# A change to a kernel

A Trainium2 kernel in Tile for eight cores. Each change is traced through the code before it is run; then its result is given, and at the end why.

## The inputs

From the reference program:

~~~python
D_MODEL = 1024
BATCH = 1
SEQ = 512
DEPTH = 2
GRID_W = 64
CTX_LEN = 256
FOUR_GROUPS = 4
FOUR_GROUP_W = D_MODEL // 16
FOUR_WIDTH = FOUR_GROUPS * FOUR_GROUP_W
RET_HEADS = 4
RET_HEAD_DIM = (3 * D_MODEL // 8) // 4
RET_WIDTH = RET_HEADS * RET_HEAD_DIM
NA_HEADS = 6
NA_HEAD_DIM = (3 * D_MODEL // 8) // 6
NA_WIDTH = NA_HEADS * NA_HEAD_DIM
PROJ_WIDTH = FOUR_WIDTH + 4 * RET_WIDTH + 3 * NA_WIDTH
SPLIT_IDX = (FOUR_WIDTH,
             FOUR_WIDTH + RET_WIDTH,
             FOUR_WIDTH + 2 * RET_WIDTH,
             FOUR_WIDTH + 3 * RET_WIDTH,
             FOUR_WIDTH + 4 * RET_WIDTH,
             FOUR_WIDTH + 4 * RET_WIDTH + NA_WIDTH,
             FOUR_WIDTH + 4 * RET_WIDTH + 2 * NA_WIDTH)
RET_CHUNK = 128
NA_WIN_ROWS = 8
NA_WIN_COLS = 16
NA_QBLOCK_COLS = 16
NA_KBLOCK_COLS = NA_QBLOCK_COLS + NA_WIN_COLS
D_FF = ((8 * D_MODEL // 3 + 255) // 256) * 256
ROPE_BASE = 10000.0
NORM_EPS = 1e-6
NEG_INF = -1e30
_drawn_inputs = setup_float32
def setup_float32(seed: int = 0) -> dict:
    key = jax.random.key(0)
    ks = jax.random.split(key, 20)
    nrm = lambda k, shape, s: jax.random.normal(k, shape, jnp.float32) * s
    gamma0 = 1.0 - 2.0 ** (-5.0 - np.arange(RET_HEADS))
    logit0 = jnp.asarray(np.log(gamma0 / (1.0 - gamma0)).astype(np.float32))
    return {
        "x": nrm(ks[0], (BATCH, SEQ, D_MODEL), 1.0),
        "c": nrm(ks[1], (BATCH, D_MODEL), 1.0),
        "ctx": nrm(ks[2], (BATCH, CTX_LEN, D_MODEL), 1.0),
        "c_ctx": nrm(ks[3], (D_MODEL,), 1.0),
        "w_ada": nrm(ks[4], (DEPTH, D_MODEL, 6 * D_MODEL), 0.5 * D_MODEL ** -0.5),
        "b_ada": nrm(ks[5], (DEPTH, 6 * D_MODEL), 0.01),
        "g_mix": 1.0 + nrm(ks[6], (DEPTH, D_MODEL), 0.05),
        "w_in": nrm(ks[7], (DEPTH, D_MODEL, PROJ_WIDTH), D_MODEL ** -0.5),
        "ret_decay_logit": logit0[None, None, :] + nrm(ks[8], (DEPTH, 2, RET_HEADS), 0.1),
        "ret_norm_g": 1.0 + nrm(ks[9], (DEPTH, RET_WIDTH), 0.05),
        "w_four": nrm(ks[10], (DEPTH, FOUR_WIDTH, FOUR_WIDTH), FOUR_WIDTH ** -0.5),
        "na_rpb": nrm(ks[11], (DEPTH, NA_HEADS, 2 * NA_WIN_ROWS - 1, 2 * NA_WIN_COLS - 1), 0.1),
        "w_out": nrm(ks[12], (DEPTH, D_MODEL, D_MODEL), D_MODEL ** -0.5),
        "g_ffn": 1.0 + nrm(ks[13], (DEPTH, D_MODEL), 0.05),
        "w1": nrm(ks[14], (DEPTH, D_MODEL, D_FF), D_MODEL ** -0.5),
        "w3": nrm(ks[15], (DEPTH, D_MODEL, D_FF), D_MODEL ** -0.5),
        "w2": nrm(ks[16], (DEPTH, D_FF, D_MODEL), D_FF ** -0.5),
        "g_final": 1.0 + nrm(ks[17], (D_MODEL,), 0.05),
    }
def setup_float32(seed=0):
    import zlib
    import numpy as np
    out = dict(_drawn_inputs(seed))
    spreads = {}
    factors = {'b_ada': 3.607, 'g_mix': 2.967, 'ret_norm_g': 6.584, 'na_rpb': 8.0, 'g_ffn': 6.245}
    for name, (base, spread) in spreads.items():
        noise = np.random.default_rng([zlib.crc32(name.encode()), seed]).standard_normal(out[name].shape)
        drawn = base * np.exp(spread * noise) if base else spread * noise
        out[name] = jnp.asarray(drawn.astype(out[name].dtype))
    for name, factor in factors.items():
        out[name] = (out[name] * factor).astype(out[name].dtype)
    return out
def setup_inputs():
    return {k: jnp.asarray(v).astype(jnp.bfloat16) for k, v in setup_float32(0).items()}
~~~

## The kernel

This version passes the check below.

~~~python
import numpy as np
import ml_dtypes
import concourse.bass as bass
from concourse import mybir
from concourse.expressions import s_assert_within, smax, smin
BF = mybir.dt.bfloat16
F32 = mybir.dt.float32
I32 = mybir.dt.int32
ACT = mybir.ActivationFunctionType
ALU = mybir.AluOpType
AX = mybir.AxisListType
G8 = [list(range(8))]
D = 1024
NEG = -1e30
EPS = 1e-6
KS = 96 ** -0.5
def input_shard_spec():
    c8 = ("core_a", "core_b", "hbm")
    return {
        "x": (None, None, c8),
        "ctx": (None, None, c8),
        "w_out": (None, None, c8),
        "w1": (None, None, c8),
        "w3": (None, None, c8),
        "w2": (None, c8, None),
        "g_mix": (None, c8),
        "g_ffn": (None, c8),
        "g_final": (c8,),
    }
def _tables():
    bf = ml_dtypes.bfloat16
    p = np.arange(128)
    ident = np.eye(128)
    tok = np.arange(512)
    nat = (tok % 8) * 64 + tok // 8
    row, col = nat // 64, nat % 64
    inv = 10000.0 ** (-np.arange(24) / 24.0)
    ar, ac = inv[:, None] * row[None], inv[:, None] * col[None]
    cos = np.zeros((128, 512)); sin = np.zeros((128, 512))
    cos[:96] = np.concatenate([np.cos(ar), np.cos(ar), np.cos(ac), np.cos(ac)])
    sin[:96] = np.concatenate([np.sin(ar), np.sin(ar), np.sin(ac), np.sin(ac)])
    perm = np.zeros((128, 128))
    for b in (0, 48):
        for i in range(24):
            perm[b + 24 + i, b + i] = -1.0
            perm[b + i, b + 24 + i] = 1.0
    w = np.arange(64)
    aw = 2 * np.pi * np.outer(w, w) / 64
    cw = np.zeros((128, 128))
    cw[:64, :64] = np.cos(aw); cw[:64, 64:] = -np.sin(aw)
    masks = []
    for j, c0 in ((0, 0), (1, 8), (3, 32)):
        cq = 16 * j + p // 8
        ws = np.clip(cq - 8, 0, 48)
        kc = c0 + np.arange(256) // 8
        masks.append((kc[None] >= ws[:, None]) & (kc[None] < ws[:, None] + 16))
    cb = np.concatenate([ident, perm, cw, cos, sin] + [np.where(m, 0.0, NEG) for m in masks], 1).astype(bf)
    nj = np.stack([nat[kb * 128 + p] for kb in range(4)], 1)
    lj = np.stack([p, p + 128], 1)
    m2 = np.stack([p < 64, p >= 64], 1)
    cf = np.concatenate([ident, nj, lj, m2], 1).astype(np.float32)
    def dft(n, pos):
        a = 2 * np.pi * ((pos[:, None] * pos[None]) % n) / n
        t = np.stack([np.cos(a), np.sin(a)], 1) / np.sqrt(n * 64.0)
        return np.ascontiguousarray(t.reshape(n // 128, 128, 2, n).transpose(1, 0, 2, 3)).astype(bf)
    return cb, cf, dft(512, nat), dft(256, np.arange(256))
def kernel(tc, ins, outs):
    nc = tc.nc
    pid = nc.partition_id()
    from contextlib import ExitStack
    es = ExitStack()
    with es:
        const = es.enter_context(tc.sbuf_pool(name="const", bufs=1))
        wp = es.enter_context(tc.sbuf_pool(name="wp", bufs=1))
        wk = es.enter_context(tc.sbuf_pool(name="wk", bufs=2))
        big = es.enter_context(tc.sbuf_pool(name="big", bufs=1))
        rxp = es.enter_context(tc.sbuf_pool(name="rxp", bufs=3))
        ps = es.enter_context(tc.psum_pool(name="ps", bufs=1))
        _body(tc, nc, ins, outs, pid, const, wp, wk, big, rxp, ps)
def _body(tc, nc, ins, outs, pid, const, wp, wk, big, rxp, ps):
    V, S, P, T = nc.vector, nc.scalar, nc.gpsimd, nc.tensor
    b4 = pid % 4
    isb = pid // 4
    bb = smax(pid, 4) - 4
    hs = bb + bb // 2
    qoff = smin(pid, 4) * 96 + isb * 1152 + hs * 64 + 256
    goff = smin(pid, 4) * 96 + bb * 64 + 1408 - isb * 1792
    qoff = s_assert_within(qoff, 256, 2048)[0]
    goff = s_assert_within(goff, 0, 1696)[0]
    hs = s_assert_within(hs, 0, 4)[0]
    cbn, cfn, dln, dcn = _tables()
    cb = const.tile([128, cbn.shape[1]], BF, name="cb")
    cf = const.tile([128, cfn.shape[1]], F32, name="cf")
    tdl = const.tile([128, 4, 2, 512], BF, name="tdl")
    tdc = const.tile([128, 2, 2, 256], BF, name="tdc")
    ident, perm, cw = cb[:, 0:128], cb[:, 128:256], cb[:, 256:384]
    cosT, sinT = cb[:, 384:896], cb[:, 896:1408]
    msk = lambda v: cb[:, 1408 + 256 * v:1664 + 256 * v]
    identf = cf[:, 0:128]
    nj = lambda kb: cf[:, 128 + kb:129 + kb]
    lj = lambda lb: cf[:, 132 + lb:133 + lb]
    hm = lambda h: cf[:, 134 + h:135 + h]
    onesb = const.tile([128, 128], BF, name="onesb")
    onesf = const.tile([128, 128], F32, name="onesf")
    V.memset(onesb[:], 1.0)
    V.memset(onesf[:], 1.0)
    prow = const.tile([14, 128], BF, name="prow")
    prow2 = const.tile([5, 128], BF, name="prow2")
    P.memset(prow2[:], 0.0)
    ld = nc.sync.dma_start
    la = nc.scalar.dma_start
    cbd = nc.inline_tensor(cbn, name="tab_cb")
    nc_cf = nc.inline_tensor(cfn, name="tab_cf")
    cv = const.tile([128, 2, 8], BF, name="cv")
    la(out=cv[:, 0, :], in_=ins["c"][0].rearrange("(p k) -> p k", k=8))
    la(out=cv[:, 1, :], in_=ins["c_ctx"][:].rearrange("(p k) -> p k", k=8))
    la(out=prow[0:12, :], in_=ins["b_ada"][:, :].rearrange("l (j n) -> (l j) n", j=6)[:, bass.ds(pid * 128, 128)])
    la(out=prow[12:14, :], in_=ins["g_mix"][:, :])
    wada = [wp.tile([128, 8, 6, 128], BF, name=f"wada{l}", tag="wada") for l in range(2)]
    def load_ada(l, j0, j1):
        src = ins["w_ada"][l].rearrange("(p k) (j n) -> p k j n", k=8, j=6)
        return [ld(out=wada[l][:, :, j, :], in_=src[:, :, j, bass.ds(pid * 128, 128)]) for j in range(j0, j1)]
    load_ada(0, 0, 2)
    xin = const.tile([128, 6, 128], BF, name="xin")
    ld(out=xin[:, 0:2, :], in_=ins["ctx"][0].rearrange("(t p) f -> p t f", p=128))
    ld(out=xin[:, 2:6, :], in_=ins["x"][0].rearrange("(t p) f -> p t f", p=128))
    csil = const.tile([128, 8, 2], BF, name="csil")
    cth = const.tile([128, 2, 8], F32, name="cth")
    S.activation(cth[:], cv[:], ACT.Tanh, scale=0.5)
    V.tensor_scalar(cth[:], cth[:], 0.5, 0.5, ALU.mult, ALU.add)
    V.tensor_tensor(csil[:], cth[:].rearrange("p v k -> p k v"), cv[:].rearrange("p v k -> p k v"), ALU.mult)
    la(out=cb[:, 0:128], in_=cbd[:, 0:128])
    la(out=cf[:, 128:], in_=nc_cf[:, 128:])
    dk = const.tile([128, 4], BF, name="dk")
    ld(out=dk[:].rearrange("p (l d) -> p l d", l=2),
       in_=ins["ret_decay_logit"][:, :, bass.ds(b4, 1)].rearrange("l d o -> o l d").broadcast_to([128, 2, 2]))
    ld(out=cf[:, 0:128], in_=nc_cf[:, 0:128])
    win = [wp.tile([128, 8, 4, 128], BF, name=f"win{l}", tag="win") for l in range(2)]
    wo = [wp.tile([128, 8, 128], BF, name=f"wo{l}") for l in range(2)]
    woh = [wp.tile([128, 2, 128], BF, name=f"woh{l}") for l in range(2)]
    wtop = [wp.tile([128, 2, 128], BF, name=f"wtop{l}") for l in range(2)]
    wf = [wp.tile([128, 2, 256], BF, name=f"wf{l}") for l in range(2)]
    w1 = [wp.tile([128, 8, 352], BF, name=f"w1{l}", tag="w1") for l in range(2)]
    w3 = [wp.tile([128, 8, 352], BF, name=f"w3{l}", tag="w3") for l in range(2)]
    w2 = [wp.tile([128, 3, 1024], BF, name=f"w2{l}", tag="w2") for l in range(2)]
    for l in range(2):
        P.memset(wo[l][64:128, 0:4, :], 0.0)
        P.memset(woh[l][:], 0.0)
    FULL, HALF = [0, 2, 3, 5], [1, 4]
    def load_win(l):
        v = ins["w_in"][l].rearrange("(k p) c -> p k c", p=128)
        r = [ld(out=win[l][:, :, j, :], in_=v[:, :, bass.ds(qoff + 384 * j, 128)]) for j in range(3)]
        return r + [ld(out=win[l][:, :, 3, :], in_=v[:, :, bass.ds(goff, 128)])]
    def load_wo(l):
        w = ins["w_out"][l]
        r = [ld(out=wo[l][0:96, 0:4, :], in_=w[256:640, :].rearrange("(h p) c -> p h c", p=96))]
        for i in range(4):
            r.append(ld(out=wo[l][0:64, 4 + i, :], in_=w[640 + 64 * FULL[i]:704 + 64 * FULL[i], :]))
        for i in range(2):
            r.append(ld(out=woh[l][0:64, i, :], in_=w[640 + 64 * HALF[i]:704 + 64 * HALF[i], :]))
        r.append(ld(out=wtop[l][:], in_=w[0:256, :].rearrange("(t p) c -> p t c", p=128)))
        r.append(ld(out=wf[l][:], in_=ins["w_four"][l].rearrange("(t p) c -> p t c", p=128)))
        return r
    erow = const.tile([128, 2, 2, 288], BF, name="erow")
    zer = const.tile([128, 288], BF, name="zer")
    P.memset(zer[:], 0.0)
    rown = nc.dram_tensor("rpbown", [2, 2, 15, 32], BF)
    rscr = [nc.dram_tensor(f"rpbscr{i}", [128, 288], BF) for i in range(4)]
    def rpb_spread():
        for i in range(4):
            ld(out=bass.AP(rscr[i], 1, [[2305, 16], [288, 8], [1, 256]]),
               in_=bass.AP(rown, i * 480 + 7 * 32, [[0, 16], [-32, 8], [1, 256]]))
    def rpb_fetch():
        for i in range(4):
            ld(out=erow[:, i // 2, i % 2, :], in_=rscr[i][:, :])
    load_win(0)
    ld(out=prow2[0:2, :], in_=ins["g_ffn"][:, :])
    ld(out=prow2[2:3, :], in_=ins["g_final"][:].unsqueeze(0))
    ld(out=prow2[3:5, 0:96], in_=ins["ret_norm_g"][:, bass.ds(b4 * 96, 96)])
    ld(out=rown[:, :, :, 31:32], in_=zer[0:60, 0:1])
    for l in range(2):
        ld(out=rown[l, :, :, 0:31], in_=ins["na_rpb"][l][bass.ds(hs, 2), :, :])
    for i in range(4):
        ld(out=rscr[i][:, :], in_=zer[:])
    rpb_spread()
    rpb_fetch()
    dep = mybir.DependencyInfo(mybir.DependencyClass.Sync, mybir.DependencyReason.DATA)
    def load_ffn(l, kk):
        v1, v3 = [ins[n][l].rearrange("(k p) c -> p k c", p=128) for n in ("w1", "w3")]
        q = [ld(out=w1[l][:, k:k + kk, :], in_=v1[:, k:k + kk, :]) for k in range(0, 8, kk)]
        q += [ld(out=w3[l][:, k:k + kk, :], in_=v3[:, k:k + kk, :]) for k in range(0, 8, kk)]
        q += [ld(out=w2[l][:, t, :], in_=ins["w2"][l][t * 128:(t + 1) * 128, :]) for t in range(2)]
        return q + [ld(out=w2[l][0:96, 2, :], in_=ins["w2"][l][256:352, :])]
    def pace(q, gate, n):
        for i, x in enumerate(q):
            tc.add_manual_dep(x.ins, (gate if i < n else q[i - n]).ins.name, dep, reason="pace")
    def late_loads(gate):
        q = [ld(out=cb[:, 128:], in_=cbd[:, 128:])]
        q.append(ld(out=tdc[:], in_=nc.inline_tensor(dcn, name="tab_dc")[:, :, :, :]))
        q += load_wo(0)
        q.append(ld(out=tdl[:], in_=nc.inline_tensor(dln, name="tab_dl")[:, :, :, :]))
        q += load_ada(0, 2, 6)
        q += load_ffn(0, 8)
        pace(q, gate, len(q))
    def paced_loads(gate):
        q = []
        hk = [slice(0, 4), slice(4, 8)]
        va = ins["w_ada"][1].rearrange("(p k) (j n) -> p k j n", k=8, j=6)
        vi = ins["w_in"][1].rearrange("(k p) c -> p k c", p=128)
        def ada_(*js):
            for j in js:
                for k in hk:
                    q.append(ld(out=wada[1][:, k, j, :], in_=va[:, k, j, bass.ds(pid * 128, 128)]))
        ada_(0, 1, 4, 5)
        for j in range(4):
            for k in hk:
                q.append(ld(out=win[1][:, k, j, :], in_=vi[:, k, bass.ds(goff if j == 3 else qoff + 384 * j, 128)]))
        ada_(2, 3)
        q.extend(load_wo(1))
        pace(q, gate, 2)
    lnk = const.tile([128, 1], F32, name="lnk")
    P.memset(lnk[:], float(np.log(KS)))
    rowp = const.tile([128, 512], F32, name="rowp")
    delta = const.tile([128, 1280], F32, name="delta")
    P.iota(rowp[:], [[1, 64], [64, 8]], base=0, channel_multiplier=0, allow_small_or_imprecise_dtypes=True)
    P.iota(delta[:, 0:896], [[1, 112], [64, 8]], base=-48, channel_multiplier=0, allow_small_or_imprecise_dtypes=True)
    P.iota(delta[:, 896:1280], [[1, 384]], base=-128, channel_multiplier=-1, allow_small_or_imprecise_dtypes=True)
    P.tensor_scalar(delta[:, 0:896], delta[:, 0:896], nj(0), None, ALU.subtract)
    Bp = [big.tile([128, 2, 3, 256], BF, name=f"Bp{l}") for l in range(2)]
    junk = const.tile([128, 1], F32, name="junk")
    def table(f, src):
        S.activation(junk[:], src, f)
    def mm(name="mm"):
        return ps.tile([128, 512], F32, name="pmm", tag="mm", bufs=3)
    def po():
        return ps.tile([128, 512], F32, name="pso", tag="o", bufs=3)
    def pt(dt=F32):
        n = 512 if dt == F32 else 1024
        return ps.tile([128, n], dt, name="pst", tag="t", bufs=2)
    mhalf = const.tile([128, 2], F32, name="mhalf")
    P.memset(mhalf[:], -0.5)
    def rsqrt(out, in_):
        P.tensor_tensor(out, in_, mhalf[:], ALU.pow)
    def rsqrt_v(out, x):
        y, a, t, m = [wk.tile([128, 2], I32 if i == 0 else F32, name=f"rq{i}", bufs=3)[:] for i in range(4)]
        V.tensor_scalar(y, x.bitcast(I32), -0.5, 1597463007.0, ALU.mult, ALU.add)
        yf = y.bitcast(F32)
        V.tensor_tensor(a, yf, yf, ALU.mult)
        V.tensor_scalar(m, yf, 0.375, None, ALU.mult)
        V.tensor_tensor(t, a, x, ALU.mult)
        V.scalar_tensor_tensor(a, t, -10.0 / 3.0, t, ALU.add, ALU.mult)
        V.scalar_tensor_tensor(out, a, 5.0, m, ALU.add, ALU.mult)
    trig = []
    def exchange(*xs):
        with tc.collective(replica_groups=G8, shared_outs=[x[1] for x in xs], sems=len(xs)) as cc:
            inc = []
            for (kind, dst, src, _), r in zip(xs, cc.sems):
                kw = {"repeat": "R p f -> S p R f"} if kind == "g" else {"rearrange": "R p S f -> S p R f"}
                inc.append(cc.remote_dma_broadcast_einops(dst, src, remote_sem=r, **kw))
                trig.append(cc.last_trigger)
            for (kind, dst, src, _), r, i in zip(xs, cc.sems, inc):
                cc.wait_inc(r, i, acquire=[dst])
        return [x[3] for x in xs]
    pp = const.tile([128, 24], F32, name="pp")
    tp = pt(BF)
    T.transpose(tp[:, 0:14], prow[:], ident[0:14, 0:14])
    V.tensor_copy(pp[:, 0:12], tp[:, 0:12])
    V.tensor_scalar(pp[:, 12:14], tp[:, 12:14], 32.0, None, ALU.mult)
    ada = [const.tile([128, 6, 2], F32, name=f"ada{l}") for l in range(2)]
    gsm = [const.tile([128, 2], F32, name=f"gsm{l}") for l in range(2)]
    gsf = [const.tile([128, 2], F32, name=f"gsf{l}") for l in range(2)]
    def do_ada(l, j0, j1):
        p = pt()
        for j in range(j0, j1):
            for k in range(8):
                T.matmul(p[:, 2 * j:2 * j + 2], lhsT=wada[l][:, k, j, :], rhs=csil[:, k, :], start=k == 0, stop=k == 7)
        for j in range(j0, j1):
            V.tensor_scalar(ada[l][:, j, :], p[:, 2 * j:2 * j + 2], pp[:, 6 * l + j:6 * l + j + 1], None, ALU.add)
        for (j, gs, gi) in ((1, gsm[l], 12 + l), (4, gsf[l], 14 + l)):
            if j0 <= j < j1:
                V.tensor_scalar(gs[:], ada[l][:, j, :], 1.0, pp[:, gi:gi + 1], ALU.add, ALU.mult)
    do_ada(0, 0, 2)
    xr = const.tile([128, 768], F32, name="xr")
    tx = pt(BF)
    for t in range(6):
        T.transpose(tx[:, t * 128:(t + 1) * 128], xin[:, t, :], ident)
    V.tensor_copy(xr[:, 0:256], tx[:, 0:256])
    for t in range(4):
        cp = V.tensor_copy if t < 2 else S.copy
        cp(xr[:, 256:768].rearrange("p (c r) -> p r c", r=8)[:, 2 * t:2 * t + 2, :],
                      tx[:, 256 + t * 128:384 + t * 128].rearrange("p (r c) -> p r c", r=2))
    CH = [(0, 1), (256, 0), (512, 0)]
    def warm(n, src=None):
        src = pays[2][:].bitcast(BF) if src is None else src
        w = pt()
        for i in range(n):
            T.matmul(w[:, 0:256], lhsT=onesb[:], rhs=src[:, 0:256], start=i == 0, stop=i == n - 1)
    def new_pay():
        return wk.tile([128, 131], F32, name="pay", bufs=3)
    last = []
    def prep_x(c, gs, sh, payf):
        c0, v = CH[c]
        x = xr[:, c0:c0 + 256]
        pay = payf[:].bitcast(BF)
        sq = wk.tile([128, 256], BF, name="sq")
        S.activation(sq[:], x, ACT.Square)
        V.tensor_scalar(pay[:, 0:256], x, gs[:, v:v + 1], None, ALU.mult)
        V.tensor_copy(pay[:, 256:258], sh)
        p = pt()
        for t in range(2):
            T.matmul(p[:, t:t + 1], lhsT=sq[:, t * 128:(t + 1) * 128], rhs=onesb[:, 0:1], start=True, stop=True)
        last.append(V.tensor_scalar(payf[:, 129:131], p[:, 0:2], D * EPS / 8, None, ALU.add))
    def xX(payf):
        rx = rxp.tile([128, 8, 131], F32, name="rx", bufs=4)
        return "g", rx[:], payf[:], rx
    def xM(c):
        rm = rxp.tile([128, 8, 384], BF, name="rm", bufs=2)
        return "g", rm[:], mixp[c][:], rm
    def xA(snd):
        rr = rxp.tile([128, 8, 256], BF, name="rr", bufs=2)
        return "a", rr[:], snd[:], rr
    def send_x(c, gs, sh):
        payf = new_pay()
        prep_x(c, gs, sh, payf)
        return exchange(xX(payf))[0]
    evac, mark, hold = [], [None], [None]
    def held(x):
        if hold[0] is not None:
            tc.add_manual_dep(x.ins, hold[0].ins.name, dep, reason="order")
        return x
    def stats(rxf, rsq=None, after=None):
        ss = wk.tile([128, 2], F32, name="ss")
        r = V.tensor_reduce(ss[:], rxf[:, :, 129:131].rearrange("p r t -> p t r"), AX.X, ALU.add)
        if after is not None:
            tc.add_manual_dep(r.ins, after.ins.name, dep, reason="order")
        rs = wk.tile([128, 2], F32, name="rs", bufs=4)
        (rsq or rsqrt)(rs[:], ss[:])
        dg = wk.tile([128, 256], F32, name="dg")
        for t in range(2):
            V.tensor_scalar(dg[:, t * 128:(t + 1) * 128], identf, rs[:, t:t + 1], None, ALU.mult)
        return rs, dg
    def spread(dg):
        p = pt()
        T.matmul(p[:, 0:256], lhsT=onesf[:], rhs=dg[:], start=True, stop=True)
        rb = wk.tile([128, 256], F32, name="rb", bufs=3)
        S.copy(rb[:], p[:, 0:256])
        return rb
    pays = [new_pay() for c in range(3)]
    for c in range(3):
        prep_x(c, gsm[0], ada[0][:, 0, :], pays[c])
    rx1 = exchange(*[xX(p) for p in pays])
    late_loads(trig[2])
    lgt = const.tile([128, 4], F32, name="lgt")
    nlg = const.tile([128, 4], F32, name="nlg")
    ksid = const.tile([128, 128], BF, name="ksid")
    tmp4 = const.tile([128, 4], F32, name="tmp4")
    lg4 = const.tile([128, 12], F32, name="lg4")
    EL = [big.tile([128, 1280 if l == 0 else 896], BF, name=f"EL{l}") for l in range(2)]
    Dx = [big.tile([128, 2, 512], BF, name=f"Dx{l}") for l in range(2)]
    def params():
        tp2 = pt(BF)
        T.transpose(tp2[:, 0:5], prow2[:], ident[0:5, 0:5])
        V.tensor_scalar(pp[:, 14:17], tp2[:, 0:3], 32.0, None, ALU.mult)
        V.tensor_scalar(pp[:, 17:19], tp2[:, 3:5], 0.5 * 96 ** 0.5, None, ALU.mult)
    def log_gamma():
        e, t, t2, q = tmp4, lg4[:, 0:4], lg4[:, 4:8], lg4[:, 8:12]
        V.tensor_scalar(e[:], dk[:], -1.0, None, ALU.mult)
        V.tensor_tensor(e[:], e[:], dk[:], ALU.min)
        S.activation(e[:], e[:], ACT.Exp)
        V.tensor_scalar(t, e[:], 2.0, None, ALU.add)
        V.reciprocal(t, t)
        V.tensor_tensor(t, t, e[:], ALU.mult)
        V.tensor_tensor(t2, t, t, ALU.mult)
        V.tensor_scalar(q, t2, 1.0 / 13, None, ALU.mult)
        for c in (11, 9, 7, 5, 3):
            V.scalar_tensor_tensor(q, q, 1.0 / c, t2, ALU.add, ALU.mult)
        V.scalar_tensor_tensor(q, q, 1.0, t, ALU.add, ALU.mult)
        V.tensor_scalar(lgt[:], dk[:], 0.0, None, ALU.min)
        V.scalar_tensor_tensor(lgt[:], q, -2.0, lgt[:], ALU.mult, ALU.add)
        V.tensor_scalar(nlg[:], lgt[:], -1.0, None, ALU.mult)
        V.tensor_scalar(ksid[:], ident, KS, None, ALU.mult)
    dsc = const.tile([2, 2, 6], F32, name="dsc")
    def decay_cols():
        for l in range(2):
            d = dsc[:, l, :]
            P.tensor_scalar(d[:, 4:5], lgt[0:2, 2 * l:2 * l + 1], identf[0:2, 0:1], None, ALU.mult)
            P.tensor_scalar(d[:, 5:6], lgt[0:2, 2 * l + 1:2 * l + 2], identf[0:2, 1:2], None, ALU.mult)
            P.tensor_tensor(d[:, 0:1], d[:, 4:5], d[:, 5:6], ALU.subtract)
            P.tensor_scalar(d[:, 1:2], d[:, 5:6], 512.0, None, ALU.mult)
            P.tensor_tensor(d[:, 2:3], d[:, 5:6], d[:, 4:5], ALU.subtract)
            P.tensor_scalar(d[:, 3:4], d[:, 4:5], 256.0, float(np.log(KS)), ALU.mult, ALU.add)
    a2s = [const.tile([128, 896], F32, name=f"da2{l}") for l in range(2)]
    def decay_ctx():
        a2 = wk.tile([128, 384], F32, name="da2", bufs=1)
        i = V.tensor_scalar(a2[:], delta[:, 896:1280], nlg[:, 1:2], None, ALU.mult)
        tc.add_manual_dep(i.ins, last[2].ins.name, dep, reason="order")
        V.scalar_tensor_tensor(a2[:], delta[:, 896:1280], lgt[:, 0:1], a2[:], ALU.mult, ALU.min)
        S.activation(EL[0][:, 896:1280], a2[:], ACT.Exp, bias=lnk[:])
        V.tensor_tensor(EL[0][:, 1024:1152], EL[0][:, 1024:1152], ksid[:], ALU.add)
    def decay_a(l):
        a2 = a2s[l]
        S.activation(a2[:], delta[:, 0:896], ACT.Copy, scale=nlg[:, 2 * l + 1:2 * l + 2])
        V.scalar_tensor_tensor(a2[:], delta[:, 0:896], lgt[:, 2 * l:2 * l + 1], a2[:], ALU.mult, ALU.min)
    def decay_b(l):
        er = wk.tile([2, 512], BF, name="de1", bufs=1)
        kk = wk.tile([2, 256], BF, name="de2", bufs=1)
        d = dsc[:, l, :]
        S.activation(er[:], rowp[0:2, :], ACT.Exp, bias=d[:, 1:2], scale=d[:, 0:1])
        S.activation(kk[:], delta[0:2, 1024:1280], ACT.Exp, bias=d[:, 3:4], scale=d[:, 2:3])
        S.activation(EL[l][:, 0:896], a2s[l][:], ACT.Exp, bias=lnk[:])
        P.tensor_tensor(EL[l][:, 384:512], EL[l][:, 384:512], ksid[:], ALU.add)
        for lb in range(2):
            p = po()
            T.matmul(p[:], lhsT=kk[:, lb * 128:(lb + 1) * 128], rhs=er[:], start=True, stop=True)
            V.tensor_copy(Dx[l][:, lb, :], p[:])
    def bias(l):
        for h in range(2):
            for v, off in ((0, 0), (1, -8), (2, -16)):
                e = erow[:, l, h, off + 16:off + 272].rearrange("p (r t) -> p t r", r=8)
                P.tensor_tensor(Bp[l][:, h, v, :].rearrange("p (t r) -> p t r", r=8), e,
                                msk(v).rearrange("p (t r) -> p t r", r=8), ALU.add)
    def fold(l):
        wft = wk.tile([128, 2, 256], BF, name="wft")
        tq = pt(BF)
        for i in range(2):
            for j in range(2):
                T.transpose(tq[:, (j * 2 + i) * 128:(j * 2 + i + 1) * 128], wf[l][:, i, j * 128:(j + 1) * 128], ident)
        V.tensor_copy(wft[:].rearrange("p j i -> p (j i)"), tq[:, 0:512])
        pf = mm()
        for g in range(4):
            for j in range(2):
                T.matmul(pf[64:128, g * 128:(g + 1) * 128], lhsT=wft[:, j, g * 64:(g + 1) * 64], rhs=wtop[l][:, j, :],
                         start=j == 0, stop=j == 1)
        V.tensor_copy(wo[l][64:128, 4:8, :].rearrange("p g c -> p (g c)"), pf[64:128, :])
    qT = big.tile([128, 768], BF, name="qT")
    kT = big.tile([128, 768], BF, name="kT")
    gT = big.tile([128, 768], BF, name="gT")
    vt = big.tile([128, 6, 130], BF, name="vt")
    P.memset(vt[:, :, 0:1], 0.0)
    P.memset(vt[:, :, 129:130], 0.0)
    mixp = [big.tile([128, 384], BF, name=f"mixp{c}") for c in range(3)]
    for c in range(3):
        P.memset(mixp[c][:], 0.0)
    bcol = [const.tile([128, 4, 2], F32, name=f"bcol{l}") for l in range(2)]
    vb = [const.tile([128, 2, 128], F32, name=f"vb{l}") for l in range(2)]
    dests = {0: qT, 1: kT, 3: gT}
    def inproj(l, c, rx, done):
        c0, v = CH[c]
        rs, dg = stats(rx, rsqrt_v if l == 0 else None, evac[-1] if l == 0 and c else None)
        rx = rx[:].bitcast(BF)
        js = [1] if (l == 1 and c == 0) else [1, 0, 3]
        pj = {}
        def group(j):
            n = 256 if j in done else 258
            p = pj[j] = mm()
            for k in range(8):
                T.matmul(p[:, 0:n], lhsT=win[l][:, k, j, :], rhs=rx[:, k, 0:n], start=k == 0, stop=k == 7)
            if j not in done:
                done.add(j)
                S.copy(bcol[l][:, j, :], p[:, 256:258])
        for j in js[:2]:
            group(j)
        rb = spread(dg)
        for j in js:
            if j not in pj:
                group(j)
            t = wk.tile([128, 256], F32, name="ipt")
            evac.append(V.tensor_tensor(t[:], pj[j][:, 0:256], rb[:], ALU.mult))
            S.activation(dests[j][:, c0:c0 + 256], t[:], ACT.Identity, bias=bcol[l][:, j, v:v + 1])
        if c == 0:
            p = mm()
            for vv in range(2):
                for k in range(8):
                    T.matmul(p[:, vv * 128:(vv + 1) * 128], lhsT=rx[:, k, 256 + vv:257 + vv].broadcast_to([128, 128]),
                             rhs=win[l][:, k, 2, :], start=k == 0, stop=k == 7)
            V.tensor_copy(vb[l][:].rearrange("p a b -> p (a b)"), p[:, 0:256])
        for t in range(2):
            p = mm()
            for k in range(8):
                T.matmul(p[:, 0:128], lhsT=rx[:, k, t * 128:(t + 1) * 128], rhs=win[l][:, k, 2, :], start=k == 0, stop=k == 7)
            mark[0] = V.scalar_tensor_tensor(vt[:, c0 // 128 + t, 1:129], p[:, 0:128], rs[:, t:t + 1], vb[l][:, v, :], ALU.mult, ALU.add)
    def rope(c):
        c0, q0 = c * 256, (c - 1) * 256
        for src, dst in ((kT, kr), (qT, qr)):
            p = po()
            held(T.matmul(p[0:96, 0:256], lhsT=perm[0:96, 0:96], rhs=src[0:96, c0:c0 + 256], start=True, stop=True))
            a = wk.tile([128, 256], BF, name="ra")
            b = wk.tile([128, 256], BF, name="rb2")
            held(V.tensor_tensor(a[0:96, :], src[0:96, c0:c0 + 256], cosT[0:96, q0:q0 + 256], ALU.mult))
            V.tensor_tensor(b[0:96, :], p[0:96, 0:256], sinT[0:96, q0:q0 + 256], ALU.mult)
            V.tensor_tensor(dst[0:96, q0:q0 + 256], a[0:96, :], b[0:96, :], ALU.add)
    qr = big.tile([128, 512], BF, name="qr")
    kr = big.tile([128, 512], BF, name="kr")
    def mixtiles():
        return {"W": wk.tile([128, 1536], BF, name="mW"), "sg": wk.tile([128, 256], BF, name="sg", bufs=3),
                "sm": wk.tile([128, 4], F32, name="msm", bufs=3), "on": wk.tile([128, 192], BF, name="mon", bufs=3)}
    def ret1(l, c, X):
        c0 = c * 256
        W = X["W"][:].rearrange("p (k f) -> p k f", f=256)
        if c:
            u = slice((c - 1) * 256, c * 256)
            keys = [(kT[0:96, lb * 128:(lb + 1) * 128], Dx[l][:, lb, u], lb) for lb in range(2)]
            keys += [(kr[0:96, kb * 128:(kb + 1) * 128], EL[l][:, 384 - 128 * kb + (c - 1) * 256:640 - 128 * kb + (c - 1) * 256], 2 + kb) for kb in range(4)]
            qq = qr[0:96, u]
        else:
            keys = [(kT[0:96, lb * 128:(lb + 1) * 128], EL[l][:, 1024 - 128 * lb:1280 - 128 * lb], lb) for lb in range(2)]
            qq = qT[0:96, 0:256]
        th = wk.tile([128, 256], BF, name="sgt")
        held(S.activation(th[0:96, :], gT[0:96, c0:c0 + 256], ACT.Tanh, scale=0.5))
        for n in range(0, len(keys), 2):
            p = po()
            i = keys[n][2]
            for m in range(2):
                held(T.matmul(p[:, m * 256:(m + 1) * 256], lhsT=keys[n + m][0], rhs=qq, start=True, stop=True))
            for m in range(2):
                V.tensor_tensor(W[:, i + m, :], p[:, m * 256:(m + 1) * 256], keys[n + m][1], ALU.mult)
        V.scalar_tensor_tensor(X["sg"][0:96, :], th[0:96, :], 1.0, gT[0:96, c0:c0 + 256], ALU.add, ALU.mult)
    def ret2(l, c, X):
        W = X["W"][:].rearrange("p (k f) -> p k f", f=256)
        nk = 6 if c else 2
        ss, rs = X["sm"][:, 0:2], X["sm"][:, 2:4]
        o = po()
        for t in range(2):
            for i in range(nk):
                T.matmul(o[:, t * 96:(t + 1) * 96], lhsT=W[:, i, t * 128:(t + 1) * 128], rhs=vt[:, i, 1:97],
                         start=i == 0, stop=i == nk - 1)
            j = wk.tile([128, 96], BF, name="rjunk")
            S.activation(j[:], o[:, t * 96:(t + 1) * 96], ACT.Square, accum_out=ss[:, t:t + 1])
        (V if c else P).tensor_scalar(ss, ss, 96 * EPS, None, ALU.add)
        (rsqrt_v if c else rsqrt)(rs, ss)
        for t in range(2):
            S.activation(X["on"][:, t * 96:(t + 1) * 96], o[:, t * 96:(t + 1) * 96], ACT.Copy, scale=rs[:, t:t + 1])
    def ret3(l, c, X):
        tq = pt(BF)
        for t in range(2):
            T.transpose(tq[0:96, t * 128:(t + 1) * 128], X["on"][:, t * 96:(t + 1) * 96], ident)
        V.scalar_tensor_tensor(mixp[c][0:96, 0:256], tq[0:96, 0:256],
                               pp[0:96, 17 + l:18 + l], X["sg"][0:96, :], ALU.mult, ALU.mult)
    PC = {0: [(2, 0, 128, 0), (3, 0, 128, 128)], 1: [(3, 0, 128, 64), (2, 64, 128, 0), (4, 0, 64, 192)],
          2: [(4, 0, 128, 64), (3, 64, 128, 0), (5, 0, 64, 192)], 3: [(4, 0, 128, 0), (5, 0, 128, 128)]}
    WS = {0: 0, 1: 64, 2: 192, 3: 256}
    qz = big.tile([128, 2, 768], BF, name="qz")
    def qsplit(c):
        for h in range(2):
            held(V.tensor_scalar(qz[:, h, c * 256:(c + 1) * 256], qT[:, c * 256:(c + 1) * 256], hm(h), 0.125, ALU.mult, ALU.mult))
    vx = big.tile([128, 2, 130], BF, name="vx")
    def vmix():
        for b in range(2):
            P.tensor_copy(vx[64:128, b, :], vt[64:128, 2 + b, :])
            P.tensor_copy(vx[0:64, b, :], vt[0:64, 4 + b, :])
    def units(c, par):
        return [(u, h, jj, 2 * (c - 1) + jj) for u, (h, jj) in enumerate(((par, 0), (par, 1), (1 - par, par)))]
    def pcs(c, j):
        if not c:
            return [(lb, 0, 128, lb * 128) for lb in range(2)]
        r = list(PC[j])
        r[1:1] = [(lb, 0, 128, 256 + lb * 128) for lb in range(2)]
        return r
    def na1(l, c, par, X):
        n = 256 if c else 0
        for u, h, jj, j in units(c, par):
            q = qz[:, h, c * 256 + jj * 128:c * 256 + (jj + 1) * 128]
            p = po()
            if c:
                var = {0: 0, 1: 1, 2: 1, 3: 2}[j]
                T.matmul(p[:, 0:256], lhsT=q, rhs=kT[:, 256 + WS[j]:512 + WS[j]], start=True, stop=False)
                T.matmul(p[:, 0:256], lhsT=ident, rhs=Bp[l][:, h, var, :], start=False, stop=True)
            T.matmul(p[:, n:n + 256], lhsT=q, rhs=kT[:, 0:256], start=True, stop=True)
            m = wk.tile([128, 1], F32, name="nm", bufs=3)
            V.tensor_reduce(m[:], p[:, 0:n + 256], AX.X, ALU.max, negate=True)
            S.activation(X["W"][:, u * 512:u * 512 + n + 256], p[:, 0:n + 256], ACT.Exp, bias=m[:], accum_out=X["sm"][:, u:u + 1])
    def na2(l, c, par, X, mid=()):
        n = 256 if c else 0
        o = po()
        rc = wk.tile([128, 4], F32, name="nrc")
        for u, h, jj, j in units(c, par):
            pieces = pcs(c, j)
            tq = pt(BF)
            for i, (vi, r0, r1, w) in enumerate(pieces):
                i = min(i, 3)
                T.transpose(tq[r0:r1, i * 128:(i + 1) * 128], X["W"][:, u * 512 + w:u * 512 + w + r1 - r0], ident)
            pT = wk.tile([128, 512], BF, name="npT", bufs=3)
            cp = S.copy if u == 1 else V.tensor_copy
            cp(pT[:, 0:n + 256], tq[:, 0:n + 256])
            vo = 1 + 64 * h
            if u < len(mid):
                mid[u]()
            np_ = min(len(pieces), 4)
            for i in range(np_):
                vv = vx[:, j - 1, vo:vo + 64] if pieces[i][1] else vt[:, pieces[i][0], vo:vo + 64]
                T.matmul(o[:, u * 64:(u + 1) * 64], lhsT=pT[:, i * 128:(i + 1) * 128], rhs=vv, start=i == 0, stop=i == np_ - 1)
            V.reciprocal(rc[:, u:u + 1], X["sm"][:, u:u + 1])
            V.tensor_scalar(X["on"][:, u * 64:(u + 1) * 64], o[:, u * 64:(u + 1) * 64], rc[:, u:u + 1], None, ALU.mult)
    def na3(l, c, par, X):
        tq = pt(BF)
        for u in range(3):
            T.transpose(tq[0:64, u * 128:(u + 1) * 128], X["on"][:, u * 64:(u + 1) * 64], ident)
        S.copy(mixp[c][0:64, 0:384], tq[0:64, 0:384])
    xc = big.tile([128, 6, 128], BF, name="xc")
    def four_a(c):
        p = po()
        for t in range(2):
            held(T.matmul(p[:, t * 128:(t + 1) * 128], lhsT=gT[:, c * 256 + t * 128:c * 256 + (t + 1) * 128], rhs=cw, start=True, stop=True))
        V.tensor_copy(xc[:, 2 * c:2 * c + 2, :].rearrange("p t f -> p (t f)"), p[:, 0:256])
    def four_b(c):
        for f in four_parts(c, 1):
            f()
    def four_parts(c, n):
        o = []
        ts = [(t, s) for t in range(4 if c else 2) for s in range(2)]
        def part(i):
            if i == 0:
                o.append(po())
            m = len(ts) // n
            for t, s in ts[i * m:(i + 1) * m]:
                tab = tdl[:, t, s, (c - 1) * 256:c * 256] if c else tdc[:, t, s, :]
                T.matmul(o[0][64:128, 0:256], lhsT=xc[:, (2 if c else 0) + t, s * 64:(s + 1) * 64], rhs=tab,
                         start=(t, s) == ts[0], stop=(t, s) == ts[-1])
            if i == n - 1:
                S.copy(mixp[c][64:128, 0:256], o[0][64:128, 0:256])
        return [lambda i=i: part(i) for i in range(n)]
    def arms(fa, fb):
        with tc.If(pid < 4) as cmp:
            fa()
        with cmp.Else():
            with tc.If(pid % 2 < 1) as cmp2:
                fb(0)
            with cmp2.Else():
                fb(1)
    def outproj(l, c, rm, payf):
        c0, v = CH[c]
        p = mm()
        for k in range(8):
            T.matmul(p[:, 0:256], lhsT=wo[l][:, k, :], rhs=rm[:, k, 0:256], start=k == 0, stop=False)
        for h in range(2):
            for par in range(2):
                T.matmul(p[:, par * 128:(par + 1) * 128], lhsT=woh[l][:, h, :], rhs=rm[:, 4 + 2 * h + par, 256:384],
                         start=False, stop=h == 1 and par == 1)
        x = xr[:, c0:c0 + 256]
        V.scalar_tensor_tensor(x, p[:, 0:256], ada[l][:, 2, v:v + 1], x, ALU.mult, ALU.add)
        prep_x(c, gsf[l], ada[l][:, 3, :], payf)
    fb = [const.tile([128, 6, 2], F32, name=f"fb{l}") for l in range(2)]
    MT = [(0, 128), (128, 128), (256, 96)]
    def up(l, c, rx, first, act):
        c0, v = CH[c]
        rs, dg = stats(rx)
        rx = rx[:].bitcast(BF)
        n = 258 if first else 256
        rb = None
        for m, (f0, fw) in enumerate(MT):
            pr = []
            for i, w in enumerate((w1[l], w3[l])):
                p = mm()
                for k in range(8):
                    T.matmul(p[0:fw, 0:n], lhsT=w[:, k, f0:f0 + fw], rhs=rx[:, k, 0:n], start=k == 0, stop=k == 7)
                if first:
                    S.copy(fb[l][0:fw, m * 2 + i, :], p[0:fw, 256:258])
                pr.append(p)
            rb = rb or spread(dg)
            t1 = wk.tile([128, 256], F32, name="t1")
            t3 = wk.tile([128, 256], F32, name="t3")
            s1 = wk.tile([128, 256], F32, name="s1")
            V.tensor_tensor(t1[0:fw, :], pr[0][0:fw, 0:256], rb[0:fw, :], ALU.mult)
            S.activation(s1[0:fw, :], t1[0:fw, :], ACT.Silu, bias=fb[l][0:fw, m * 2, v:v + 1])
            V.tensor_tensor(t3[0:fw, :], pr[1][0:fw, 0:256], rb[0:fw, :], ALU.mult)
            V.scalar_tensor_tensor(act[0:fw, m, :], t3[0:fw, :], fb[l][0:fw, m * 2 + 1, v:v + 1], s1[0:fw, :], ALU.add, ALU.mult)
    def down(l, act, snd):
        for s in range(0, 8, 2):
            p = mm()
            for e in range(2):
                for m, (f0, fw) in enumerate(MT):
                    T.matmul(p[:, e * 256:(e + 1) * 256], lhsT=w2[l][0:fw, m, (s + e) * 128:(s + e + 1) * 128],
                             rhs=act[0:fw, m, :], start=m == 0, stop=m == 2)
            S.copy(snd[:, s:s + 2, :].rearrange("p s f -> p (s f)"), p[:])
    def ffn_reduce(l, c, rr):
        c0, v = CH[c]
        p = mm()
        for k in range(8):
            T.matmul(p[:, 0:256], lhsT=ident, rhs=rr[:, k, :], start=k == 0, stop=k == 7)
        x = xr[:, c0:c0 + 256]
        V.scalar_tensor_tensor(x, p[:, 0:256], ada[l][:, 5, v:v + 1], x, ALU.mult, ALU.add)
    def final(c):
        c0, v = CH[c]
        x = xr[:, c0:c0 + 256]
        payf = new_pay()
        pay = payf[:].bitcast(BF)
        sq = wk.tile([128, 256], BF, name="sq")
        xg = wk.tile([128, 256], BF, name="xg")
        S.activation(sq[:], x, ACT.Square)
        V.tensor_scalar(xg[:], x, pp[:, 16:17], None, ALU.mult)
        p = pt()
        for t in range(2):
            T.matmul(p[:, t:t + 1], lhsT=sq[:, t * 128:(t + 1) * 128], rhs=onesb[:, 0:1], start=True, stop=True)
        V.tensor_scalar(payf[:, 128:130], p[:, 0:2], D * EPS / 8, None, ALU.add)
        tq = pt(BF)
        for t in range(2):
            T.transpose(tq[:, t * 128:(t + 1) * 128], xg[:, t * 128:(t + 1) * 128], ident)
        V.tensor_copy(pay[:, 0:256], tq[:, 0:256])
        rff = rxp.tile([128, 8, 131], F32, name="rx", bufs=4)
        exchange(("g", rff[:, :, 0:130], payf[:, 0:130], None))
        rf = rff[:].bitcast(BF)
        ss = wk.tile([128, 2], F32, name="ss")
        V.tensor_reduce(ss[:], rff[:, :, 128:130].rearrange("p r t -> p t r"), AX.X, ALU.add)
        rs = wk.tile([128, 2], F32, name="rs", bufs=4)
        rsqrt(rs[:], ss[:])
        ov = outs[0][0].rearrange("(r c) f -> c r f", r=8)
        for t in range(2):
            y = wk.tile([128, 1024], BF, name="y")
            src = rf[:, :, t * 128:(t + 1) * 128]
            V.tensor_scalar(y[:].rearrange("p (r f) -> p r f", r=8), src, rs[:, t:t + 1], None, ALU.mult)
            cc = (c0 - 256 + t * 128) // 8
            nc.sync.dma_start(out=ov[cc:cc + 16, :, :], in_=y[:])
    new_snd = lambda: wk.tile([128, 8, 256], BF, name="snd")
    new_act = lambda: wk.tile([128, 3, 256], BF, name="act")
    done = set()
    log_gamma()
    decay_cols()
    warm(20)
    with tc.If(pid < 4):
        decay_ctx()
        decay_a(0)
        decay_b(0)
    inproj(0, 0, rx1[0], done)
    inproj(0, 1, rx1[1], done)
    with tc.If(pid > 3):
        bias(0)
    inproj(0, 2, rx1[2], done)
    params()
    hold[0] = mark[0]
    X0, X1 = mixtiles(), mixtiles()
    def stage(*fs):
        def fa():
            for k, l, c, X in fs:
                {1: ret1, 2: ret2, 3: ret3}[k](l, c, X)
        def fb(par):
            for k, l, c, X in fs:
                {1: na1, 2: na2, 3: na3}[k](l, c, par, X)
        return fa, fb
    def phase(fs, ea=None, eb=None, pa=None, pb=None):
        fa, fb = stage(*fs)
        def a():
            if pa:
                pa()
            fa()
            if ea:
                ea()
        def b(par):
            if pb:
                pb()
            fb(par)
            if eb:
                eb()
        arms(a, b)
    X2 = mixtiles()
    def mix0_a():
        ret1(0, 0, X0)
        rope(1)
        ret2(0, 0, X0)
        rope(2)
        ret1(0, 1, X1)
        ret3(0, 0, X0)
    def mix0_b(par):
        qsplit(0)
        na1(0, 0, par, X0)
        four_a(0)
        qsplit(1)
        vmix()
        bias(1)
        na2(0, 0, par, X0, four_parts(0, 2))
        na3(0, 0, par, X0)
        na1(0, 1, par, X1)
    def mix1_a():
        ret2(0, 1, X1)
        ret3(0, 1, X1)
    def mix1_b(par):
        four_a(1)
        four_a(2)
        na2(0, 1, par, X1, four_parts(1, 2))
        na3(0, 1, par, X1)
    def mix2_a():
        ret1(0, 2, X2)
        ret2(0, 2, X2)
        ret3(0, 2, X2)
        decay_a(1)
        decay_b(1)
    def mix2_b(par):
        qsplit(2)
        na1(0, 2, par, X2)
        na2(0, 2, par, X2, four_parts(2, 2))
        na3(0, 2, par, X2)
    arms(mix0_a, mix0_b)
    hold[0] = None
    (rm0,) = exchange(xM(0))
    fold(0)
    do_ada(0, 2, 6)
    arms(mix1_a, mix1_b)
    (rm1,) = exchange(xM(1))
    pay0, pay1 = new_pay(), new_pay()
    outproj(0, 0, rm0, pay0)
    rx3 = {}
    (rx3[0],) = exchange(xX(pay0))
    paced_loads(trig[-1])
    arms(mix2_a, mix2_b)
    (rm2,) = exchange(xM(2))
    act0, snd0 = new_act(), new_snd()
    table(ACT.Silu, mixp[1][:, 0:1])
    up(0, 0, rx3[0], True, act0)
    outproj(0, 1, rm1, pay1)
    (rx3[1],) = exchange(xX(pay1))
    down(0, act0, snd0)
    (rr0,) = exchange(xA(snd0))
    pay2, payn = new_pay(), new_pay()
    outproj(0, 2, rm2, pay2)
    (rx3[2],) = exchange(xX(pay2))
    act1, snd1 = new_act(), new_snd()
    up(0, 1, rx3[1], False, act1)
    do_ada(1, 0, 2)
    do_ada(1, 4, 6)
    ffn_reduce(0, 0, rr0)
    prep_x(0, gsm[1], ada[1][:, 0, :], payn)
    down(0, act1, snd1)
    rx1 = {}
    rx1[0], rr1 = exchange(xX(payn), xA(snd1))
    act2, snd2 = new_act(), new_snd()
    up(0, 2, rx3[2], False, act2)
    ffn_reduce(0, 1, rr1)
    pay1 = new_pay()
    prep_x(1, gsm[1], ada[1][:, 0, :], pay1)
    down(0, act2, snd2)
    rx1[1], rr2 = exchange(xX(pay1), xA(snd2))
    done = set()
    inproj(1, 0, rx1[0], done)
    do_ada(1, 2, 4)
    fold(1)
    table(ACT.Exp, vb[1][:, 0, 0:1])
    ffn_reduce(0, 2, rr2)
    rx1[2] = send_x(2, gsm[1], ada[1][:, 0, :])
    pace(load_ffn(1, 4), trig[-1], 2)
    inproj(1, 1, rx1[1], done)
    arms(lambda: rope(1), lambda par: (qsplit(1), four_a(1)))
    inproj(1, 2, rx1[2], done)
    X1, X2 = mixtiles(), mixtiles()
    def mix_a():
        rope(2)
        ret1(1, 1, X1)
        ret2(1, 1, X1)
        ret1(1, 2, X2)
        ret3(1, 1, X1)
    def mix_b(par):
        na1(1, 1, par, X1)
        qsplit(2)
        vmix()
        four_a(2)
        na2(1, 1, par, X1, four_parts(1, 2))
        na3(1, 1, par, X1)
        na1(1, 2, par, X2)
    arms(mix_a, mix_b)
    (rm1,) = exchange(xM(1))
    phase([(2, 1, 2, X2)], eb=lambda: four_b(2))
    phase([(3, 1, 2, X2)])
    (rm2,) = exchange(xM(2))
    table(ACT.Silu, mixp[2][:, 0:1])
    pay1, pay2 = new_pay(), new_pay()
    outproj(1, 1, rm1, pay1)
    (rx3[1],) = exchange(xX(pay1))
    warm(8, pay1[:].bitcast(BF))
    outproj(1, 2, rm2, pay2)
    (rx3[2],) = exchange(xX(pay2))
    act1, act2, snd1, snd2 = new_act(), new_act(), new_snd(), new_snd()
    up(1, 1, rx3[1], True, act1)
    down(1, act1, snd1)
    (rr1,) = exchange(xA(snd1))
    up(1, 2, rx3[2], False, act2)
    ffn_reduce(1, 1, rr1)
    final(1)
    down(1, act2, snd2)
    (rr2,) = exchange(xA(snd2))
    ffn_reduce(1, 2, rr2)
    final(2)
~~~

## The check

Each version is built for the chip and then run in the instruction-level simulator with its race detector on. The run must end, and the outputs must be finite and agree with the reference within bounds. A version can fail by a data race, a semaphore race, a deadlock, NaN or inf, wrong values, a read of memory that it has not written, or a refusal by the build. The simulator fills memory that was never written with NaN and refuses most reads of bytes that still belong to an earlier tile. Tile gives a tile its slot at its first write; tiles of one tag take their slots in the order in which the code first writes them, while other ready work may be reordered; a deadlock over slots is found when the kernel is built.

## Change 1, to the kernel above

~~~diff
--- before.py
+++ after.py
@@ -200,7 +200,6 @@
         q += load_wo(0)
         q.append(ld(out=tdl[:], in_=nc.inline_tensor(dln, name="tab_dl")[:, :, :, :]))
         q += load_ada(0, 2, 6)
-        q += load_ffn(0, 8)
         pace(q, gate, len(q))
     def paced_loads(gate):
         q = []
@@ -408,7 +407,7 @@
         S.activation(er[:], rowp[0:2, :], ACT.Exp, bias=d[:, 1:2], scale=d[:, 0:1])
         S.activation(kk[:], delta[0:2, 1024:1280], ACT.Exp, bias=d[:, 3:4], scale=d[:, 2:3])
         S.activation(EL[l][:, 0:896], a2s[l][:], ACT.Exp, bias=lnk[:])
-        P.tensor_tensor(EL[l][:, 384:512], EL[l][:, 384:512], ksid[:], ALU.add)
+        (V if l else P).tensor_tensor(EL[l][:, 384:512], EL[l][:, 384:512], ksid[:], ALU.add)
         for lb in range(2):
             p = po()
             T.matmul(p[:], lhsT=kk[:, lb * 128:(lb + 1) * 128], rhs=er[:], start=True, stop=True)
@@ -754,10 +753,8 @@
     X2 = mixtiles()
     def mix0_a():
         ret1(0, 0, X0)
+        ret2(0, 0, X0)
         rope(1)
-        ret2(0, 0, X0)
-        rope(2)
-        ret1(0, 1, X1)
         ret3(0, 0, X0)
     def mix0_b(par):
         qsplit(0)
@@ -770,8 +767,11 @@
         na3(0, 0, par, X0)
         na1(0, 1, par, X1)
     def mix1_a():
+        rope(2)
+        ret1(0, 1, X1)
         ret2(0, 1, X1)
         ret3(0, 1, X1)
+        decay_a(1)
     def mix1_b(par):
         four_a(1)
         four_a(2)
@@ -781,7 +781,6 @@
         ret1(0, 2, X2)
         ret2(0, 2, X2)
         ret3(0, 2, X2)
-        decay_a(1)
         decay_b(1)
     def mix2_b(par):
         qsplit(2)
@@ -791,6 +790,7 @@
     arms(mix0_a, mix0_b)
     hold[0] = None
     (rm0,) = exchange(xM(0))
+    pace(load_ffn(0, 4), trig[-1], 2)
     fold(0)
     do_ada(0, 2, 6)
     arms(mix1_a, mix1_b)
@@ -803,7 +803,7 @@
     arms(mix2_a, mix2_b)
     (rm2,) = exchange(xM(2))
     act0, snd0 = new_act(), new_snd()
-    table(ACT.Silu, mixp[1][:, 0:1])
+    table(ACT.Silu, mixp[2][:, 0:1])
     up(0, 0, rx3[0], True, act0)
     outproj(0, 1, rm1, pay1)
     (rx3[1],) = exchange(xX(pay1))
~~~

### Trace

1. Hunks, in order.
 - `late_loads` loses `load_ffn(0, 8)`: w1[0], w3[0], w2[0] (tags w1, w3, w2, one slot each).
 - `decay_b`: the add on `EL[l][:, 384:512]` goes to V for l=1.
 - `mix0_a`: ret2(0,0) before rope(1); rope(2) and ret1(0,1,X1) leave (kr, qr, X1, tag o).
 - `mix1_a`: gains rope(2), ret1(0,1,X1) and, at its end, `decay_a(1)` (a2s[1]).
 - `mix2_a`: loses `decay_a(1)`.
 - After xM(0): `pace(load_ffn(0, 4), trig[-1], 2)`.
 - `table(ACT.Silu, ...)` reads mixp[2] instead of mixp[1].

2. Are the FFN weights complete before use? `load_ffn(0, 4)` gives k in (0, 4), so w1[:,0:4], w1[:,4:8], the same for w3, w2 t=0 and t=1, and `w2[l][0:96, 2, :]`: seven DMAs. `up` reads k=0..7, columns 0..351; `down` reads rows 0:fw with fw=96 for m=2. Rows 96..127 of the last w2 block are never read. The first reader is `up(0, 0, ...)`, written well after the loads, so the read-after-write edges are recorded. Every byte has a writer.

3. Does the pacing make a cycle? Trip 0 and 1 wait on trig[-1], which is xM(0)'s trigger, the last append before this line. Trip 2 waits on q[0], trip 6 on q[4]. All edges point backwards in code. xM(0) needs mixp[0], which depends on vt, tdc, xc and EL[0]; none needs w1, w3 or w2. The late loads, including `load_ada(0, 2, 6)`, are paced on trig[2] only. `paced_loads` comes afterwards with a later gate; its wada[1] slot waits for do_ada(0,2,6), which reads wada[0] from late loads. Nothing upstream of xM(0) waits for these seven.

4. One-slot tags: w1[0] is first written here; w1[1] by the later `pace(load_ffn(1, 4), ...)`, after up(0,2). The order in code is still l=0, then l=1, and the release comes from matmuls before it. No inversion.

5. The V add, l=1: `EL[1]` is 896 wide, ksid is [128,128], both bf16 in SBUF from partition 0. The Trainium skill's VectorE page warns about two SBUF inputs starting in different quadrants; both begin in quadrant 0. The writer is `S.activation(EL[l][:, 0:896], ...)` on another engine, and the tracked dependency carries it. ksid comes from log_gamma.

6. New order in mix0_a. ret1(0,0) has two keys, from kT and EL[0][:,1024:], qq from qT: no kr. ret2(0,0) reads W blocks 0 and 1 and vt blocks 0 and 1, all written. ret3 needs `on` and `sg`, both before it. Tag o takes one tile for ret1, one for ret2, two for rope(1); each has its reader right after it, so three slots suffice.

7. Does ret1(0,1) still see all of kr? It reads four kr blocks, columns 0..511. rope(1) filled 0..255 in mix0_a and rope(2) fills 256..511 at the head of mix1_a, before ret1. ret1(0,2) in mix2_a follows both. hold is None by then, so `held` adds no edge; those edges were ordering only, and the data edges to qT, kT, gT from inproj(0,2) remain.

8. Tag mW has two slots and three tiles. X0's W is first written in mix0, X1's still in mix0 but now only by `na1(0, 1, par, X1)` in the other arm, X2's in mix2. X2 takes X0's slot, whose last readers are ret2/na2(0,0) in mix0. On cores 0 to 3, X1's W is written by ret1 in mix1_a (blocks 0..5) before ret2 reads six blocks, so no unwritten bytes are read. sg, msm and mon have three slots each. The address is shared by the arms, as X0's already is. How the builder books a claim made in only one arm is not printed; no printed line makes it conflict.

9. a2s[1] is a const tile of its own: `decay_a(1)` writes it in mix1_a under pid < 4, and decay_b(1) reads it in mix2_a under pid < 4. delta and nlg were set early. EL[1] and Dx[1] are read first in layer 1.

10. `table` on mixp[2][:, 0:1]: all partitions were zeroed by the memset, then overwritten in mix2 by finite values. xM(2) only reads mixp[2]; the result goes to junk, which feeds nothing.

11. No fault found. The riskiest new access is X1's W across the arms, closed by ret1 preceding ret2 in mix1_a and by X2 first being written in mix2. The weight move is closed by the recorded edge to `up(0, 0, ...)`. The forecast is a pass, with some doubt left for the cross-arm slot claim.

Verdict before the run: it passes the check (chance of passing: 85 in 100).

### Result

The version passed the check.

## Why change 1 passed

A near version read memory that it had not written, or went out of bounds:

~~~text
concourse.bass_interp.WorkerFailure: Worker process crashed during simulation: 1 (exit code 1), 2 (exit code 1), 3 (exit code 1), 4 (exit code 1)
Worker 1 raised RuntimeError: Attempt to read data for sbuf tensor kr_338 (id: 87) accessed memory that's uninitialized
(The other workers' errors are in this exception's `raised`, and on stderr.)
~~~

From that version to this one:

~~~diff
--- before.py
+++ after.py
@@ -768,7 +768,7 @@
         na1(0, 1, par, X1)
     def mix1_a():
+        rope(2)
         ret1(0, 1, X1)
         ret2(0, 1, X1)
-        rope(2)
         ret3(0, 1, X1)
         decay_a(1)
~~~

`ret1(0, 1, X1)` is where this could most easily break. With c=1 its key list takes `kr[0:96, kb * 128:(kb + 1) * 128]` for kb 0 to 3, so it reads columns 0 to 511. `rope(c)` fills `dst[0:96, q0:q0 + 256]` with q0 = (c - 1) * 256: `rope(1)` gives columns 0 to 255 and `rope(2)` 256 to 511. A c=1 step thus needs both calls.

Before the change, `rope(2)` stood ahead of `ret1(0, 1, X1)` in `mix0_a`. Now both are in `mix1_a`, and `rope(2)` comes first there. Tile derives a read-after-write edge only from a write traced earlier, so the code order decides.

The near version put `rope(2)` after `ret2(0, 1, X1)`. Its message names `kr_338` as uninitialized, most likely columns 256 to 511, since `rope(1)` had filled the rest in `mix0_a`. Four workers failed, and four cores take the `pid < 4` arm.

The rule comes from the code, from Tile's tracing and from the message; no skill page is needed. The moved weight loads still precede `up(0, 0, rx3[0], True, act0)`.

On a chip. No chip run of this version is shown, and a pass in the simulator leaves that open.

The trace in hindsight. The forecast was right. Step 7 decided it: four `kr` blocks, columns 0..511, half of them from `rope(2)`.

False steps. Step 6, "two keys, from kT and EL[0][:,1024:]": the slice is `EL[l][:, 1024 - 128 * lb:1280 - 128 * lb]`, so the key with lb = 1 takes columns 896 to 1151; `decay_ctx` fills 896 to 1279, so both are written. Step 8, "two slots and three tiles": `mixtiles()` is called five times, three of them in layer 0. Step 9, "EL[1] and Dx[1] are read first in layer 1": the add in `decay_b(1)` reads `EL[1][:, 384:512]` in `mix2_a`; the claim holds for Dx[1]. Step 10, "all partitions were zeroed by the memset, then overwritten": on cores 0 to 3, `ret3` writes rows 0:96 and rows 96 to 127 keep zero.

Step 11 ranked X1's W above `kr`. Step 8's cross-arm slot claim rested on unprinted builder behaviour; the pass settles it for this version.

To carry over. When a producer that fills part of a shared tile moves together with its reader, list the columns that the reader takes and check that every producer call for them is still traced before it and runs on the cores that run the reader.
